# A change to a kernel

A Trainium2 kernel in raw Bass. Each change is traced through the code before it is run; then its result is given, and at the end why.

## The inputs

From the reference program:

~~~python
D_MODEL = 1024
BATCH = 1
SEQ = 1024
DEPTH = 1
MLA_HEADS = 8
Q_LORA_RANK = 256
KV_LORA_RANK = 128
QK_NOPE_DIM = 64
QK_ROPE_DIM = 32
V_HEAD_DIM = 64
ROPE_THETA = 10000.0
Q_BLOCK = 128
SSM_GROUP = 16
SSM_GROUPS = 32
SSM_WIDTH = SSM_GROUP * SSM_GROUPS
SSM_STATE = 64
DT_MIN = 0.001
DT_MAX = 0.1
D_FF = 2816
FFN_RES = 0.5
EPS = 1e-6
N_BRANCH = 2
MAX_POS_OFFSET = 4096
OFF_CQ = 0
OFF_CKV = OFF_CQ + Q_LORA_RANK
OFF_KR = OFF_CKV + KV_LORA_RANK
OFF_U = OFF_KR + QK_ROPE_DIM
OFF_GA = OFF_U + SSM_WIDTH
OFF_GS = OFF_GA + D_MODEL
IN_PROJ = OFF_GS + D_MODEL
kernel_name = "hybrid_mla_s5_macaron_encoder"
~~~

The reference program's inputs, by name, type and shape:

~~~text
x: float32 [1, 1024, 1024]
positions: int32 [1, 1024]
ffn1_norm: float32 [1, 1024]
ffn1_w_gate: float32 [1, 1024, 2816]
ffn1_w_up: float32 [1, 1024, 2816]
ffn1_w_down: float32 [1, 2816, 1024]
mix_norm: float32 [1, 1024]
w_in: float32 [1, 1024, 2976]
q_norm: float32 [1, 256]
w_uq: float32 [1, 256, 768]
kv_norm: float32 [1, 128]
w_ukv: float32 [1, 128, 1024]
w_o_attn: float32 [1, 512, 1024]
ssm_lambda_re: float32 [1, 2, 32, 64]
ssm_lambda_im: float32 [1, 2, 32, 64]
ssm_log_dt: float32 [1, 2, 32]
ssm_b_re: float32 [1, 2, 32, 64, 16]
ssm_b_im: float32 [1, 2, 32, 64, 16]
ssm_c_re: float32 [1, 2, 32, 16, 64]
ssm_c_im: float32 [1, 2, 32, 16, 64]
ssm_d: float32 [1, 512]
w_glu: float32 [1, 512, 1024]
b_glu: float32 [1, 1024]
w_o_ssm: float32 [1, 512, 1024]
w_out: float32 [1, 1024, 1024]
ffn2_norm: float32 [1, 1024]
ffn2_w_gate: float32 [1, 1024, 2816]
ffn2_w_up: float32 [1, 1024, 2816]
ffn2_w_down: float32 [1, 2816, 1024]
final_norm: float32 [1024]
~~~

## The kernel

This version passes the check below. Parts that the changes do not touch are left out, as marked.

~~~python
import math
from contextlib import ExitStack
import numpy as np
import concourse.bass as bass
from concourse import mybir
F32 = mybir.dt.float32
F32R = mybir.dt.float32r
I32 = mybir.dt.int32
ALU = mybir.AluOpType
ACT = mybir.ActivationFunctionType
AX = mybir.AxisListType
def two_pi_parts():
# ... lines 13 to 18 left out
P = 128
SEQ = 1024
D = 1024
F = 2816
ST = SEQ // P
KT = D // P
HALF = 512
# ... lines 26 to 69 left out
    for part in TWO_PI_PARTS:
# ... lines 71 to 73 left out
class ColumnProduct:
    def __init__(self, nc, ctx, tag, w, tiles, rhs_hi, rhs_lo, psum, slot0=0, room=None, S=2):
        sb = lambda n, s, d=F32: ctx.enter_context(nc.sbuf_tensor(f"{tag}_{n}", s, d))
        sem = semaphores(nc, ctx, tag)
        self.K, self.S = w.shape[0] // P, S
# ... lines 79 to 123 left out
class RowProduct:
    def __init__(self, nc, ctx, tag, jobs, lhs, psum):
        sb = lambda n, s, d=F32: ctx.enter_context(nc.sbuf_tensor(f"{tag}_{n}", s, d))
        sem = semaphores(nc, ctx, tag)
        self.jobs, self.lhs, self.psum = jobs, lhs, psum
# ... lines 129 to 141 left out
        for at, cols in parts:
# ... lines 143 to 186 left out
class Norm:
    def __init__(self, nc, ctx, tag, gain, rows, ident, nT_hi, nT_lo, psum, dump):
        sb = lambda n, s, d=F32: ctx.enter_context(nc.sbuf_tensor(f"{tag}_{n}", s, d))
        sem = semaphores(nc, ctx, tag)
        self.gain, self.rows, self.ident = gain, rows, ident
        self.hi, self.lo, self.psum, self.dump = nT_hi, nT_lo, psum, dump
# ... lines 193 to 196 left out
        self.s_xn, self.s_tr, self.s_hi, self.s_lo = map(sem, ("xn", "tr", "nhi", "nlo"))
# ... lines 198 to 244 left out
    def dve_low(self, dve, m):
        part = lambda a: a[:, :, m * P:(m + 1) * P]
        dve.wait_ge(self.s_hi, m + 1)
        dve.tensor_tensor(part(self.lo), self.turned(m), part(self.hi).bitcast(F32), ALU.subtract).then_inc(self.s_lo, 1)
# ... lines 249 to 260 left out
    def act_high(self, act, m):
        act.wait_ge(self.s_tr, m + 1)
        act.copy(self.hi[:, :, m * P:(m + 1) * P], self.turned(m)).then_inc(self.s_hi, 1)
    def pe(self, pe, m):
        pe.wait_ge(self.s_xn, m + 1)
        if m >= 4:
            pe.wait_ge(self.s_lo, m - 1)
# ... lines 268 to 288 left out
QR, KVR, NOPE, ROPE, VH, HEADS = 256, 128, 64, 32, 64, 8
# ... lines 290 to 296 left out
class Tables:
    CHUNK_AT, CHUNKS, PAIR = 35, 16, 2
    def __init__(self, nc, ctx, w, psum, ident, ring_at, tail_at, E_dram, C_dram, kern_dram, lam8_dram):
        sem = semaphores(nc, ctx, "tb")
        at = lambda n, s, where: nc.alloc_sbuf_tensor_at(f"tb_{n}", s, F32, offset=where)
        KB = 1024
# ... lines 303 to 357 left out
    def sync_end(self, sp):
        for n, each in (("out_c", 16), ("out_e", 16), ("out_k", 48)):
            sp.wait_ge(self.s[n], each * self.CHUNKS)
# ... lines 361 to 396 left out
    def scalar(self, act):
# ... lines 398 to 402 left out
        act.copy(self.lam[:], self.turned_lam).then_inc(s["mag"], 1)
# ... lines 404 to 413 left out
        for ch in range(self.CHUNKS):
# ... lines 415 to 420 left out
            act.copy(self.E[:], self.turned_x).then_inc(s["e"], 1)
# ... lines 422 to 425 left out
            act.copy(self.kern[:, :, 0:P], self.kern_out[:, :, 0:P]).then_inc(s["ko"], 1)
            act.copy(self.kern[0:SG, :, P:P + SG], self.kern_out[0:SG, :, P:P + SG]).then_inc(s["ko"], 1)
# ... lines 428 to 431 left out
        add = lambda o, a, b: link(dve.tensor_tensor(o, a, b, ALU.add))
# ... lines 433 to 527 left out
    def gpsimd(self, pool, ch):
        s, g = self.s, slice(self.PAIR * ch, self.PAIR * (ch + 1))
# ... lines 530 to 535 left out
        def outer(o, p0, v0, p1, v1, op, done, i):
            pool.tensor_tensor(o, power(p0), chan(v0), ALU.mult).then_inc(s["free"], 1)
            if i % 2:
                pool.wait_ge(done, 2 * ch + 1)
            elif i:
                pool.wait_ge(s["x"], 2 * ch + 2)
            elif ch:
# ... lines 543 to 545 left out
            pool.tensor_tensor(o, o, self.tmp[:], op).then_inc(done, 1)
# ... lines 547 to 549 left out
        outer(self.X[:, 0], PX[:, 0], Bb[:, 0], PX[:, 1], Bb[:, 1], ALU.subtract, s["x"], 0)
# ... lines 551 to 554 left out
        outer(self.C[:, 1], PC[:, 0], C0[:, 1], PC[:, 1], C0[:, 0], ALU.subtract, s["cc2"], 3)
PAIRS = F // (2 * P)
MATS = 2 * PAIRS
FT = F // P
QUAD = ST // 2
# ... lines 560 to 567 stand in the diff
        sem = semaphores(nc, ctx, tag)
        KB = 1024
        sizes = dict(B_hi=56 * KB, B_lo=56 * KB, A_hi=14 * KB, A_lo=14 * KB, raw=16 * KB, S=8 * KB, ring=8 * KB)
# ... lines 571 to 575 left out
        at = lambda n, s, d, region, off=0: nc.alloc_sbuf_tensor_at(f"{tag}_{n}", s, d, offset=where[region] + off)
        stat = sb("stat", [P, 5, ST])
        B_hi, B_lo = (at(n, [P, PRODUCTS, KH, HALF], F32R, n) for n in ("B_hi", "B_lo"))
        A_hi, A_lo = (at(n, [P, PRODUCTS, KH, P], F32R, n) for n in ("A_hi", "A_lo"))
        raw = [at(f"raw{j}", [P, KT, 2 * P], F32, "raw", 8 * KB * j) for j in range(2)]
        S = at("S", [P, 4, KH, P], F32, "S")
        g, h = (rows[:, 2 * i:2 * i + 2, :].rearrange("p t (a d) -> p (t a) d", a=2) for i in range(2))
        t1, t2, t3 = rows[:, 4, 0:HALF], rows[:, 4, HALF:], rows[:, 5, 0:HALF]
        xn = [at(f"xn_{n}", [P, 2, D], F32, n, 6 * KB) for n in ("A_hi", "A_lo")]
        dump, gb = at("dump", [P, D], F32, "A_lo"), at("gb", [P, D], F32, "ring")
        T = at("T", [P, 4, HALF], F32, "raw", 8 * KB)
        wd_raw = [at(f"wd_raw{k}", [P, D], F32, ("B_hi", "B_lo")[k % 4 // 2], 8 * KB * (k // 4) + 4 * KB * (k % 2)) for k in range(FT)]
# ... lines 588 to 599 stand in the diff
            turns = {"pe": Tables.tensor, "act": Tables.scalar, "dve": Tables.vector}[name](tb, eng) if tb else None
            def go_on(n, q):
                if turns:
                    tb.slot[name] = PRODUCTS * n + q
# ... lines 604 to 607 left out
        s_gain, s_sq, s_xn, s_T, s_tr, s_bhi, s_blo = map(sem, ("gain", "sq", "xn", "T", "tr", "bhi", "blo"))
        s_kept = sem("kept")
        s_raw = [sem(f"raw_in{j}") for j in range(2)]
        s_sum, s_hi, s_lo, s_mm = map(sem, ("sum", "hi", "lo", "mm"))
        s_t1, s_t2, s_t3, s_c22, s_c21, s_c12 = map(sem, ("t1", "t2", "t3", "c22", "c21", "c12"))
# ... lines 613 to 620 stand in the diff
        FINAL = (4, 5, 6, 7, 0, 1, 2, 3)
        weights = [w.rearrange("(k p) f -> p k f", p=P) for w in (w_gate, w_up)]
        bank = lambda b: psum[:, b, :]
# ... lines 624 to 626 left out
        order = [(i, i + QUAD) for i in range(QUAD)]
        unit_bank = lambda q, i: psum[:, 4 * (q % 2) + i, :]
        def tile_done(eng, q, i):
            if i < QUAD - 1:
                eng.wait_ge(s_tile, q * (QUAD - 1) + i + 1)
            else:
                eng.wait_ge(s_unit, (q + 1) * PAIRS)
        @block.sync
        def _(sp):
            def load_matrix(n):
                p, j = n // 2, n % 2
                for t in range(2):
# ... lines 639 to 647 stand in the diff
            sp.dma_start(gb[:], gain.rearrange("(a d) -> a d", a=1).broadcast_to([P, D])).then_inc(s_gain, 16)
            if x is not None:
                for pair in order[1:]:
# ... lines 651 to 655 left out
            sp.wait_ge(s_tr, PRODUCTS * QUAD)
            load_matrix(1)
            if tb:
                tb.sync(sp)
            for p in range(PAIRS):
                for j in range(2):
                    n = 2 * p + j
                    if n + 2 < MATS:
                        sp.wait_ge(s_lo, PRODUCTS * (n + 1))
# ... lines 665 to 692 stand in the diff
                for i, m in enumerate(FINAL):
                    sp.wait_ge(s_y, i + 1)
                    sp.dma_start(finish[1][m * P:(m + 1) * P, :], rows[:, m, :]).then_inc(s_out, 16)
                sp.wait_ge(s_out, 16 * ST)
        @block.scalar
        def _(act):
# ... lines 699 to 705 left out
            def blocks_high(i):
                for q in range(PRODUCTS):
                    act.wait_ge(s_tr, PRODUCTS * i + q + 1)
                    act.copy(B_hi[:, q, :, i * P:(i + 1) * P], blocks(q)).then_inc(s_bhi, 1)
            def high(n, q):
                j = n % 2
                src = (raw[j][:, 0:4, 0:P], S[:, 1], raw[j][:, 4:8, 0:P], S[:, 2], S[:, 0], raw[j][:, 4:8, P:], S[:, 3])[q]
                summed = (0, 2, 0, 3, 1, 0, 4)[q]
                if n:
                    act.wait_ge(s_mm, PRODUCTS * (n - 1) + q + 1)
                elif q >= 3:
                    act.wait_ge(s_tr, PRODUCTS * QUAD)
# ... lines 718 to 721 left out
                act.copy(A_hi[:, q], src).then_inc(s_hi, 1)
            def matrix(n):
# ... lines 724 to 729 left out
                for q in range(PRODUCTS):
                    act.wait_ge(s_mm, PRODUCTS * n + q + 1)
                    if q == 0:
                        if n:
                            act.wait_ge(s_t3, n)
                        elif x is None:
                            act.wait_ge(s_kept, 16)
                        act.copy(t1, bank(a)).then_inc(s_t1, 1)
                    if q == 2 and not j:
                        if p:
                            act.wait_ge(s_h11, p)
# ... lines 741 to 748 stand in the diff
                if v >= 2:
                    act.wait_ge(s_unit, v - 1)
                elif v == 0:
# ... lines 752 to 766 stand in the diff
            norm.root(act, 0, slice(0, 2))
            square(2)
            norm.root(act, 1, slice(2, 4))
            square(3)
            norm.root(act, 2, slice(4, 6))
            norm.root(act, 3, slice(6, 8))
# ... lines 773 to 776 left out
            blocks_high(2)
            blocks_high(3)
            for q in range(3, PRODUCTS):
# ... lines 780 to 805 stand in the diff
                    for m in range(FGROUPS[i].start, FGROUPS[i].stop):
                        final_square(m)
                    last.root(act, i, FGROUPS[i])
        def low_half(eng, n, q):
            j = n % 2
            src = (raw[j][:, 0:4, 0:P], S[:, 1], raw[j][:, 4:8, 0:P], S[:, 2], S[:, 0], raw[j][:, 4:8, P:], S[:, 3])[q]
            eng.wait_ge(s_hi, PRODUCTS * n + q + 1)
            eng.tensor_tensor(A_lo[:, q], src, A_hi[:, q].bitcast(F32), ALU.subtract).then_inc(s_lo, 1)
        @block.vector
        def _(dve):
            def rstd(i):
                norm.inverse(dve, i, slice(2 * i, 2 * i + 2))
            def variance(i):
                dve.wait_ge(s_sq, 2 * i + 2)
                norm.var(dve, i, slice(2 * i, 2 * i + 2))
            def scaled(i):
                for j, m in enumerate(order[i]):
                    if i >= 2:
                        dve.wait_ge(s_tr, PRODUCTS * (i - 1))
                    elif i == 0:
# ... lines 826 to 828 left out
            def blocks_low(i):
                sl = slice(i * P, (i + 1) * P)
                for q in range(PRODUCTS):
                    dve.wait_ge(s_bhi, PRODUCTS * i + q + 1)
                    dve.tensor_tensor(B_lo[:, q, :, sl], blocks(q), B_hi[:, q, :, sl].bitcast(F32), ALU.subtract).then_inc(s_blo, 1)
            def low(n, q):
                low_half(dve, n, q)
            def unit_low(v):
                if v >= UNITS:
                    return
# ... lines 839 to 847 stand in the diff
            scaled(0)
            variance(1)
            rstd(1)
# ... lines 851 to 861 left out
            for q in range(3, PRODUCTS):
                low(0, q)
            def matrix(n):
                p, j = n // 2, n % 2
                a, b, c = banks[j]
                dst = h if j else g
                for q in range(PRODUCTS):
                    dve.wait_ge(s_mm, PRODUCTS * n + q + 1)
                    if q == 1:
# ... lines 871 to 876 stand in the diff
                        dve.tensor_tensor(t3, bank(b), t1, ALU.add).then_inc(s_t3, 1)
# ... lines 878 to 884 stand in the diff
                    if q == 6:
                        dve.wait_ge(s_t2, n + 1)
# ... lines 887 to 931 stand in the diff
                                         op0=ALU.mult, op1=ALU.mult).then_inc(s_y, 1)
# ... lines 933 to 962 stand in the diff
                final_var(1)
                last.inverse(dve, 1, FGROUPS[1])
                final_row(4)
                final_row(5)
                final_var(2)
                last.inverse(dve, 2, FGROUPS[2])
                final_row(6)
                final_row(7)
        @block.gpsimd
        def _(pool):
            def combine(i):
                lo_, hi_ = (xn[i % 2][:, j, :] for j in range(2))
                B11, B21, B12, B22 = lo_[:, 0:HALF], lo_[:, HALF:], hi_[:, 0:HALF], hi_[:, HALF:]
                if i:
                    pool.wait_ge(s_tr, PRODUCTS * i)
                pool.wait_ge(s_xn, 2 * i + 2)
                pool.tensor_tensor(T[:, 0], B12, B11, ALU.subtract).then_inc(s_T, 1)
                pool.tensor_tensor(T[:, 2], B22, B12, ALU.subtract).then_inc(s_T, 1)
                pool.wait_ge(s_T, 4 * i + 1)
                pool.tensor_tensor(T[:, 1], B22, T[:, 0], ALU.subtract).then_inc(s_T, 1)
                pool.wait_ge(s_T, 4 * i + 3)
                pool.tensor_tensor(T[:, 3], B21, T[:, 1], ALU.subtract).then_inc(s_T, 1)
            def sums(n, part=slice(0, 4)):
                r = raw[n % 2]
                A11, A21, A12, A22 = r[:, 0:4, 0:P], r[:, 0:4, P:], r[:, 4:8, 0:P], r[:, 4:8, P:]
                pool.wait_ge(s_raw[n % 2], 32 * (n // 2 + 1))
                for i, (a, b, op, q) in list(enumerate(((A21, A22, ALU.add, 4), (S[:, 0], A11, ALU.subtract, 1),
                                                   (A11, A21, ALU.subtract, 3), (A12, S[:, 1], ALU.subtract, 6))))[part]:
                    if n:
                        pool.wait_ge(s_lo, PRODUCTS * (n - 1) + q + 1)
                    if i in (1, 3):
                        pool.wait_ge(s_sum, 4 * n + (1 if i == 1 else 2))
                    pool.tensor_tensor(S[:, i], a, b, op).then_inc(s_sum, 1)
            combine(0)
            combine(1)
            sums(0)
            combine(2)
# ... lines 1000 to 1047 stand in the diff
                lo_, hi_ = (xn[i % 2][:, j, :] for j in range(2))
                ready = ((s_xn, 2 * i + 1), (s_T, 4 * i + 3), (s_xn, 2 * i + 1), (s_T, 4 * i + 2), (s_T, 4 * i + 1), (s_T, 4 * i + 4), (s_xn, 2 * i + 2))
                for q, src in enumerate((lo_[:, 0:HALF], T[:, 1], lo_[:, HALF:], T[:, 2], T[:, 0], T[:, 3], hi_[:, HALF:])):
                    pe.wait_ge(*ready[q])
                    if i:
                        pe.wait_ge(s_blo, PRODUCTS * (i - 1) + q + 1)
                    for k in range(KH):
                        t = pe.transpose(psum[:, q, k * P:(k + 1) * P], src[:, k * P:(k + 1) * P], ident[:])
                    t.then_inc(s_tr, 1)
            def product(out, q, first, last):
                for k in range(KH):
                    mm = three_passes(pe, out, A_hi[:, q, k, :], A_lo[:, q, k, :], B_hi[:, q, k, :], B_lo[:, q, k, :], first and k == 0, last and k == KH - 1, not first)
                mm.then_inc(s_mm, 1)
            def matrix(p, j, first):
                n = 2 * p + j
                a, b, c = banks[j]
                for q, (out, begin, end) in enumerate(((a, True, True), (b, True, True), (a, False, True), (b, False, True),
                                                       (c, True, True), (b, True, True), (c, False, True))):
                    pe.wait_ge(s_lo, n * PRODUCTS + q + 1)
                    if first and j == 0:
                        pe.wait_ge(s_blo, PRODUCTS * (QUAD - 1) + q + 1)
# ... lines 1069 to 1080 left out
                    if q == 6:
                        pe.wait_ge(s_c22, n + 1)
                    product(bank(out), q, begin, end)
                    tables_on(n, q)
# ... lines 1085 to 1101 stand in the diff
            tables_on = beside(pe, "pe")
            for i in range(QUAD):
                turn(i)
            for j in range(2):
                matrix(0, j, True)
            for p in range(1, PAIRS):
                for j in range(2):
                    matrix(p, j, False)
            if tb:
                pe.wait_ge(tb.s["e"], tb.CHUNKS)
                pe.wait_ge(tb.s["ko"], 2 * tb.CHUNKS)
            for v in range(UNITS):
# ... lines 1114 to 1122 left out
def tools(nc, ctx, tag):
    sb = lambda n, s, d=F32: ctx.enter_context(nc.sbuf_tensor(f"{tag}_{n}", s, d))
    return sb, semaphores(nc, ctx, tag)
def project_phase(nc, w, rows, ident, psum, nT_hi, nT_lo, u, kept, latent_rows, trig_rows, E_dram):
    with Phase(nc) as ctx:
        sb, sem = tools(nc, ctx, "pj")
# ... lines 1129 to 1131 left out
        half = ROPE // 2
        latent = [(0, slice(0, OFF_U)), (OFF_U, slice(OFF_KR + half, OFF_U)), (OFF_U + half, slice(OFF_KR, OFF_KR + half))]
        def lhs(j, k, m):
            sl = slice(m * P, (m + 1) * P) if j == 0 else slice(m, SEQ, T)
# ... lines 1136 to 1147 left out
        def _(sp):
# ... lines 1149 to 1154 left out
            for part, gain in zip(parts, (w["q_norm"], w["kv_norm"])):
                sp.dma_start(gz[:, part], gain[0:1, :].broadcast_to([P, part.stop - part.start])).then_inc(s_gz, 16)
# ... lines 1157 to 1171 left out
        def _(act):
            norm.act(act, lambda e, m: None, lambda m: None)
            for j in range(2):
                for k in range(KT):
                    rp.high(act, j * KT + k)
                    if j == 1 and k == 1:
                        for m in range(ST):
                            rp.wait_bank(act, 0, m)
                            act.copy(zrow[:, m, :], psum[:, m, 0:ZW]).then_inc(rp.read, 1)
# ... lines 1181 to 1194 left out
            for m in range(ST):
                rp.wait_bank(act, 1, m)
                act.copy(u[:, :, m, :], psum[:, m, :].rearrange("p (g i) -> p g i", i=SG)).then_inc(rp.read, 1)
        @block.vector
        def _(dve):
            norm.dve(dve)
            link = Chain(dve, s_zlink)
            for n in range(NU):
# ... lines 1203 to 1213 left out
                if n == KT + 5:
                    dve.wait_ge(s_zsq, 2 * ST)
                    for i, part in enumerate(parts):
                        dve.tensor_scalar(zstat[:, 1, i], zstat[:, 0, i], 1.0 / (part.stop - part.start), EPS, ALU.mult, ALU.add).then_inc(s_zvar, 1)
# ... lines 1218 to 1228 left out
        def _(pe):
            for m in range(ST):
                norm.pe(pe, m)
            pe.wait_ge(norm.s_lo, ST)
            rp.products(pe)
class Gates:
    def __init__(self, nc, ctx, tag, w_in, nT_hi, nT_lo, psum, gates, room):
        sb, sem = tools(nc, ctx, tag)
# ... lines 1237 to 1241 left out
    def store(self, sp, n):
        gp = self.gp
        for half in range(2):
# ... lines 1245 to 1248 left out
            sp.dma_start(self.gates[n * P:(n + 1) * P, half * HALF:(half + 1) * HALF], self.sig[:, half, :]).then_inc(self.out[half], 16)
    def sync(self, sp):
# ... lines 1251 to 1254 left out
        for half in range(2):
            sp.wait_ge(self.out[half], 16 * self.N)
    def sigmoid(self, act, n):
        gp = self.gp
        act.wait_ge(gp.mm_done, n + 1)
        for half in range(2):
            if n:
                act.wait_ge(self.out[half], 16 * n)
            act.activation(self.sig[:, half, :], gp.ps[n % 2][:, half, :], ACT.Sigmoid).then_inc(gp.read[n % 2] if half else self.first, 1)
# ... lines 1264 to 1267 left out
def ssm_phase(nc, w, rows, rows_at, ident, psum, nT_hi, nT_lo, u, gates, kern_dram, C_dram, lam8_dram):
    with Phase(nc) as ctx:
        sb, sem = tools(nc, ctx, "ss")
# ... lines 1271 to 1343 left out
        def _(act):
            def state(q):
# ... lines 1346 to 1348 left out
                act.copy(H[0:64, 1:CH + 1, c, g0:g0 + 4], ps[0:64]).then_inc(s["ec"], 1)
                act.copy(H[64:128, CH:0:-1, c, g0:g0 + 4], ps[64:128]).then_inc(s["ec"], 1)
# ... lines 1351 to 1356 left out
            def forward(b):
# ... lines 1358 to 1363 left out
                for c in range(2):
                    act.copy(Hn[b % 2][0:64, c].rearrange("p g c -> p c g"), H[0:64, 0:CH, c, PB * b:PB * b + PB]).then_inc(s["fw"], 1)
# ... lines 1366 to 1430 left out
def glu_phase(nc, w, ident, psum, y, gates, partial):
    with Phase(nc) as ctx:
        sb, sem = tools(nc, ctx, "gl")
# ... lines 1434 to 1442 left out
        s_b, s_t, s_hi, s_lo, s_sig, s_vhi, s_vlo = map(sem, ("b", "t", "yhi", "ylo", "sig", "vhi", "vlo"))
# ... lines 1444 to 1449 left out
        bank = lambda n: psum[:, 4 + n % 4, :].rearrange("p (t c) -> p t c", t=4)
# ... lines 1451 to 1532 left out
def attention_phase(nc, w, ident, psum, rows_at, latent_rows, trig_rows, aT_hi, aT_lo):
    with Phase(nc) as ctx:
        sb, sem = tools(nc, ctx, "at")
        KD, HALF_R, LAG, SLOTS_P, PARTS = NOPE + ROPE, ROPE // 2, 2, 3, 2
        PROJECT_AT, QUERIES_AT = (0, 1, 4, 5), (2, 3)
        C, S, Rp = slice(64, 96), slice(96, 128), slice(64, 128)
        at = lambda n, s, d, where: nc.alloc_sbuf_tensor_at(f"at_{n}", s, d, offset=rows_at + where)
        KB = 1024
# ... lines 1541 to 1558 left out
        spread, scale = sb("spread", [VH, HALF]), sb("scale", [VH, HALF])
# ... lines 1560 to 1590 left out
        def values_after(g):
            J, part = (g - 4 - LAG) // 4, (g - LAG) % 4
# ... lines 1593 to 1595 left out
        def _(sp):
            for i in range(4):
                sp.dma_start(zrow[:, 2 * i:2 * i + 2, :], latent_rows[2 * i * P:(2 * i + 2) * P, :].rearrange("(m p) z -> p m z", p=P)).then_inc(s_rows[i], 16)
            def load(n):
                if n:
                    sp.wait_ge(s["w_lo"], n)
                nq = n * KD
# ... lines 1603 to 1917 left out
def merge_phase(nc, w, psum, rows, kept, aT_hi, aT_lo, gates, partial):
    with Phase(nc) as ctx:
        sb, sem = tools(nc, ctx, "mg")
        mT_hi, mT_lo = sb("mT_hi", [P, KT, SEQ], F32R), sb("mT_lo", [P, KT, SEQ], F32R)
        gate, part, val = sb("gate", [P, 2, SEQ]), sb("part", [P, 2, SEQ]), sb("val", [P, 2, SEQ])
# ... lines 1923 to 1927 left out
        s_sum, s_hi, s_lo, s_kept = sem("sum"), sem("hi"), sem("lo"), sem("kept")
# ... lines 1929 to 2003 left out
def build(nc, w, out):
    gates = nc.dram_tensor("gates", [2 * D, SEQ], F32, kind="Internal").ap()
    partial = nc.dram_tensor("partial", [D, SEQ], F32, kind="Internal").ap()
    kept = nc.dram_tensor("kept", [SEQ, D], F32, kind="Internal").ap()
# ... lines 2008 to 2012 left out
    hidden = nc.dram_tensor("hidden", [PAIRS, 2, 4, P, HALF], F32, kind="Internal").ap()
    with ExitStack() as ctx:
        rows_at = -(-nc.sbuf_base // 32) * 32
        rows = ctx.enter_context(nc.sbuf_tensor("rows", [P, ST, D], F32))
        ident = ctx.enter_context(nc.sbuf_tensor("ident", [P, P], F32))
        psum = ctx.enter_context(nc.psum_tensor("psum", [P, 8, HALF], F32))
# ... lines 2019 to 2032 left out
        ffn_phase(nc, "f2", w["ffn2_norm"][0], w["ffn2_w_gate"][0], w["ffn2_w_up"][0], w["ffn2_w_down"][0], rows, ident, psum,
                  hidden, kept, finish=(w["final_norm"], out[0]))
# ... lines 2035 to 2037 left out
def rope_const():
    half, at = ROPE // 2, P - 2 * ROPE
# ... lines 2040 to 2058 left out
~~~

## The check

Each version is built for the chip and then run in the instruction-level simulator with its race detector on. The run must end, and the outputs must be finite and agree with the reference within bounds. A version can fail by a data race, a semaphore race, a deadlock, NaN or inf, wrong values, a read of memory that it has not written, or a refusal by the build. The simulator fills memory that was never written with NaN and refuses most reads of bytes that still belong to an earlier tile. The race detector takes semaphore waits and drains, with what follows from them, as order. Queue order serves between TensorE's matmuls and transposes, except in the row-tile case below; on another engine it does not order a compute instruction's write after an earlier compute instruction's read, whatever the distance. It also counts as data races, when nothing orders them, two engines on one PSUM bank and 32-partition quadrant, reads included; two matmuls from different row tiles of one tiling mode into one bank and quadrant; and two Pool instructions in which different Q7 cores both read or both write the same 16 partitions, the cores being counted from each operand's start partition. A wait on an engine's compute instruction covers its earlier compute instructions. Most reads of SBUF or PSUM bytes last written under another tensor's name are refused, padding included.

## Change 1, to the kernel above

~~~diff
--- before.py
+++ after.py
@@ -560,8 +560,9 @@
 KH = KT // 2
 PRODUCTS = 7
 GATE_BANKS, UP_BANKS = (7, 0, 1), (2, 3, 4)
-COMBINED = (1, 3, 4, 5)
-STORED = ((0, 0), (1, 2), (0, 2), (1, 3), (1, 1), (0, 1), (0, 3))
+STORED = ((0, 0), (1, 1), (1, 3), (1, 2), (0, 1), (0, 2), (0, 3))
+WD_BLOCKS = ((0, 0), (0, 0), (0, 1), (0, 0), (0, 0), (1, 0), (1, 1))
+COMBINING = 4
 def ffn_phase(nc, tag, gain, w_gate, w_up, w_down, rows, ident, psum, hidden, residual, x=None, finish=None, tables=None):
     with Phase(nc) as ctx:
         sb = lambda n, s, d=F32: ctx.enter_context(nc.sbuf_tensor(f"{tag}_{n}", s, d))
@@ -588,12 +589,11 @@
         wd = [[at(f"wd{u}{i}", [P, HALF], F32R, "S", 2 * KB * (2 * u + i)) for i in range(2)] for u in range(2)]
         hh = [[at(f"hh{u}{i}", [P, HALF], F32R, "ring", 2 * KB * (2 * u + i)) for i in range(2)] for u in range(2)]
         h_raw = [at(f"h_raw{u}", [P, HALF], F32, "raw", 2 * KB * u) for u in range(8)]
-        tt = [at(f"tt{i}", [P, HALF], F32, "A_hi", 2 * KB * i) for i in range(2)]
-        tu, tv = at("tu", [P, HALF], F32, "A_hi", 4 * KB), at("tv", [P, HALF], F32, "A_hi", 6 * KB)
-        u1, u2 = at("u1", [P, QUAD, HALF], F32, "B_hi", 48 * KB), at("u2", [P, QUAD, HALF], F32, "B_lo", 48 * KB)
+        u1, u5, u7 = at("u1", [P, QUAD, HALF], F32, "B_hi", 48 * KB), at("u5", [P, QUAD, HALF], F32, "B_lo", 48 * KB), at("u7", [P, QUAD, HALF], F32, "A_hi")
         fgain, fdump = (at(n, [P, D], F32, "B_lo", 40 * KB + 4 * KB * i) for i, n in enumerate(("fgain", "fdump")))
         left, right = slice(0, HALF), slice(HALF, D)
         wd_block = lambda i, j, k: wd_raw[k + i * PAIRS][:, (left, right)[j]]
+        wd_of = lambda q, k: wd_block(*WD_BLOCKS[q], k)
         UNITS = PRODUCTS * PAIRS
         tb = Tables(nc, ctx, *tables[:1], psum, ident, where["ring"], tables[1] + 22 * KB, *tables[2:]) if tables else None
         def beside(eng, name):
@@ -613,8 +613,8 @@
         s_g11, s_grest, s_h11, s_h, s_hout = map(sem, ("g11", "grest", "h11", "h", "hout"))
         s_wd, s_hraw = [sem(f"wd_in{i}") for i in range(-(-FT // 4))], [sem(f"h_in{i}") for i in range(8)]
         s_dhi, s_dlo, s_unit, s_tile, s_res, s_hs = map(sem, ("dhi", "dlo", "unit", "tile", "res", "hs"))
-        s_tt, s_tu, s_tv, s_u1, s_u2, s_u3, s_half = map(sem, ("tt", "tu", "tv", "u1", "u2", "u3", "half"))
-        s_o11, s_o22, s_o21, s_o12 = map(sem, ("o11", "o22", "o21", "o12"))
+        s_tt, s_u1, s_u5, s_u7, s_v, s_w, s_gout = map(sem, ("tt", "u1", "u5", "u7", "v", "w", "gout"))
+        s_o11, s_o12, s_o21, s_o22 = map(sem, ("o11", "o12", "o21", "o22"))
         last = Rstd(stat, sem("fvar"), sem("fsqrt"), sem("flink"))
         s_fgain, s_fsq, s_y, s_out = map(sem, ("fgain", "fsq", "y", "out"))
         FGROUPS = (slice(0, 4), slice(4, 6), slice(6, 8))
@@ -639,9 +639,15 @@
                     at = (p + t * PAIRS) * P
                     sp.dma_start(raw[j][:, :, t * P:(t + 1) * P], weights[j][:, :, at:at + P]).then_inc(s_raw[j], 16)
             def store_pair(p):
-                sp.wait_ge(s_hs, 4 * (p + 1))
-                sp.dma_start(hidden[p, 0].rearrange("q f s -> f q s"), h).then_inc(s_hout, 16)
-                sp.dma_start(hidden[p, 1, 1:4].rearrange("q f s -> f q s"), g[:, 1:4]).then_inc(s_hout, 16)
+                sp.wait_ge(s_h, p + 1)
+                sp.dma_start(hidden[p, 0, 0:3].rearrange("q f s -> f q s"), h[:, 0:3]).then_inc(s_hout, 16)
+                sp.wait_ge(s_hs, 4 * p + 3)
+                sp.dma_start(hidden[p, 1, 1:4].rearrange("q f s -> f q s"), g[:, 1:4]).then_inc(s_gout, 16)
+                sp.wait_ge(s_hs, 4 * p + 4)
+                sp.dma_start(hidden[p, 0, 3], h[:, 3]).then_inc(s_hout, 16)
+            def load_unit(v):
+                q, k = v // PAIRS, v % PAIRS
+                sp.dma_start(h_raw[v % 8][:], hidden[(k,) + STORED[q]]).then_inc(s_hraw[v % 8], 16)
             if x is not None:
                 for m in order[0]:
                     sp.dma_start(rows[:, m, :], x[m * P:(m + 1) * P, :]).then_inc(s_x[m], 16)
@@ -665,28 +671,35 @@
                         load_matrix(n + 2)
                     if j == 0 and p:
                         store_pair(p - 1)
+                    if n == MATS - 1:
+                        sp.wait_ge(s_lo, PRODUCTS * MATS)
+                        sp.wait_ge(s_hout, 32 * (PAIRS - 1))
+                        sp.wait_ge(s_gout, 16 * (PAIRS - 1))
+                        for v in range(8):
+                            load_unit(v)
+                        sp.wait_ge(s_mm, PRODUCTS * (MATS - 1) + 1)
+                        for k in range(4):
+                            sp.dma_start(wd_raw[k][:], w_down[k * P:(k + 1) * P, :]).then_inc(s_wd[0], 16)
                     if tb and n >= 6:
                         tb.sync_chunk(sp, n - 6)
-            def load_unit(v):
-                q, k = v // PAIRS, v % PAIRS
-                sp.dma_start(h_raw[v % 8][:], hidden[(k,) + STORED[q]]).then_inc(s_hraw[v % 8], 16)
-            sp.wait_ge(s_hout, 32 * (PAIRS - 1))
-            sp.wait_ge(s_lo, PRODUCTS * MATS)
-            for v in range(8):
-                load_unit(v)
-            for k in range(FT):
+            for k in range(4, FT):
                 if k % 4 == 0:
                     sp.wait_ge(s_mm, PRODUCTS * (MATS - 1) + k // 4 + 1)
                 sp.dma_start(wd_raw[k][:], w_down[k * P:(k + 1) * P, :]).then_inc(s_wd[k // 4], 16)
             store_pair(PAIRS - 1)
-            sp.wait_ge(s_hout, 32 * PAIRS)
-            if tb:
-                tb.sync_end(sp)
+            for v in range(8, 12):
+                sp.wait_ge(s_dlo, 2 * (v - 7))
+                if v == PAIRS - 1:
+                    sp.wait_ge(s_hout, 32 * PAIRS)
+                    sp.wait_ge(s_gout, 16 * PAIRS)
+                load_unit(v)
             for m in range(ST):
                 sp.dma_start(rows[:, m, :], residual[m * P:(m + 1) * P, :]).then_inc(s_res, 16)
             if finish:
                 sp.dma_start(fgain[:], finish[0].rearrange("(a d) -> a d", a=1).broadcast_to([P, D])).then_inc(s_fgain, 16)
-            for v in range(8, UNITS):
+            if tb:
+                tb.sync_end(sp)
+            for v in range(12, UNITS):
                 sp.wait_ge(s_dlo, 2 * (v - 7))
                 load_unit(v)
             if finish:
@@ -741,8 +754,8 @@
                         act.activation(g[:, 0], bank(a), ACT.Silu).then_inc(s_g11, 1)
                     if n + 1 < MATS:
                         high(n + 1, q)
-                    elif q == 4:
-                        unit_high(0)
+                    elif q in (4, 5):
+                        unit_high(q - 4)
                     tables_on(n, q)
             def unit_high(v):
                 q, k = v // PAIRS, v % PAIRS
@@ -752,15 +765,12 @@
                     act.wait_ge(s_lo, PRODUCTS * MATS)
                 act.wait_ge(s_hraw[v % 8], 16 * (v // 8 + 1))
                 act.copy(hh[v % 2][0][:], h_raw[v % 8][:]).then_inc(s_dhi, 1)
-                if q in COMBINED:
-                    act.wait_ge(s_tt, COMBINED.index(q) * PAIRS + k + 1)
-                    src = tt[v % 2][:]
+                if 1 <= q <= COMBINING:
+                    act.wait_ge(s_tt, (q - 1) * PAIRS + k + 1)
                 else:
-                    i, j = ((0, 0), None, (1, 0), None, None, None, (1, 1))[q]
-                    t = k + i * PAIRS
+                    t = k + WD_BLOCKS[q][0] * PAIRS
                     act.wait_ge(s_wd[t // 4], 16 * min(4, FT - t // 4 * 4))
-                    src = wd_block(i, j, k)
-                act.copy(wd[v % 2][0][:], src).then_inc(s_dhi, 1)
+                act.copy(wd[v % 2][0][:], wd_of(q, k)).then_inc(s_dhi, 1)
             tables_on = beside(act, "act")
             square(0)
             square(1)
@@ -780,26 +790,29 @@
                 high(0, q)
             for n in range(MATS):
                 matrix(n)
-            def first_copy(i):
-                tile_done(act, 0, i)
-                act.copy(u1[:, i, :], unit_bank(0, i)).then_inc(s_u1, 1)
+            def keep(q, i):
+                tile_done(act, q, i)
+                dst, done = ((u1, s_u1), (u5, s_u5), (u7, s_u7))[q]
+                act.copy(dst[:, i, :], unit_bank(q, i)).then_inc(done, 1)
             def final_square(i):
                 m = FINAL[i]
                 if m >= QUAD:
-                    act.wait_ge(s_o21, m - QUAD + 1)
+                    act.wait_ge(s_o21, 2 * QUAD + m - QUAD + 1)
+                    act.wait_ge(s_o22, QUAD + m - QUAD + 1)
                 else:
-                    act.wait_ge(s_o12, m + 1)
+                    act.wait_ge(s_o11, QUAD + m + 1)
+                    act.wait_ge(s_o12, QUAD + m + 1)
                 if i:
                     act.wait_ge(s_fsq, i)
                 act.activation(fdump[:], rows[:, m, :], ACT.Square, accum_out=stat[:, 0, i:i + 1]).then_inc(s_fsq, 1)
-            for v in range(1, UNITS):
+            for v in range(2, UNITS):
                 q, k = v // PAIRS, v % PAIRS
                 unit_high(v)
-                if q == 1 and k < QUAD:
-                    first_copy(k)
-                if finish and q == PRODUCTS - 1 and 4 <= k < 8:
-                    final_square(k - 4)
-                if finish and q == PRODUCTS - 1 and k == 8:
+                if 1 <= q <= 3 and k < QUAD:
+                    keep(q - 1, k)
+                if finish and q == PRODUCTS - 1 and 3 <= k < 7:
+                    final_square(k - 3)
+                if finish and q == PRODUCTS - 1 and k == 7:
                     last.root(act, 0, FGROUPS[0])
             if finish:
                 for i in (1, 2):
@@ -839,9 +852,16 @@
                 q, k = v // PAIRS, v % PAIRS
                 dve.wait_ge(s_dhi, 2 * v + 1)
                 dve.tensor_tensor(hh[v % 2][1][:], h_raw[v % 8][:], hh[v % 2][0][:].bitcast(F32), ALU.subtract).then_inc(s_dlo, 1)
-                i, j = ((0, 0), None, (1, 0), None, None, None, (1, 1))[q] or (0, 0)
                 dve.wait_ge(s_dhi, 2 * v + 2)
-                dve.tensor_tensor(wd[v % 2][1][:], tt[v % 2][:] if q in COMBINED else wd_block(i, j, k), wd[v % 2][0][:].bitcast(F32), ALU.subtract).then_inc(s_dlo, 1)
+                dve.tensor_tensor(wd[v % 2][1][:], wd_of(q, k), wd[v % 2][0][:].bitcast(F32), ALU.subtract).then_inc(s_dlo, 1)
+            def pair_sum(p, i):
+                if i == 1:
+                    dve.wait_ge(s_hs, 4 * p + 1)
+                if i == 3:
+                    dve.wait_ge(s_hs, 4 * p + 3)
+                out, a, b, op = ((g[:, 1], h[:, 3], h[:, 1], ALU.add), (g[:, 2], g[:, 1], h[:, 0], ALU.subtract),
+                                 (g[:, 3], h[:, 0], h[:, 3], ALU.subtract), (h[:, 3], h[:, 2], g[:, 2], ALU.subtract))[i]
+                dve.tensor_tensor(out, a, b, op).then_inc(s_hs, 1)
             tables_on = beside(dve, "dve")
             variance(0)
             rstd(0)
@@ -871,6 +891,8 @@
                         dve.wait_ge(s_t1, n + 1)
                         dve.tensor_tensor(t2, bank(b), t1, ALU.add).then_inc(s_t2, 1)
                     if q == 2 and j:
+                        if p:
+                            dve.wait_ge(s_hout, 32 * p)
                         dve.wait_ge(s_g11, p + 1)
                         dve.tensor_tensor(h[:, 0], bank(a), g[:, 0], ALU.mult).then_inc(s_h11, 1)
                     if q == 3:
@@ -878,7 +900,7 @@
                     if q == 4:
                         dve.wait_ge(s_t3, n + 1)
                         if p and not j:
-                            dve.wait_ge(s_hout, 32 * p)
+                            dve.wait_ge(s_gout, 16 * p)
                         dve.tensor_tensor(dst[:, 1], bank(c), t3, ALU.add).then_inc(s_c22, 1)
                     if q == 5:
                         dve.tensor_tensor(dst[:, 2], bank(b), t3, ALU.add).then_inc(s_c21, 1)
@@ -887,45 +909,62 @@
                         dve.tensor_tensor(dst[:, 3], bank(c), t2, ALU.add).then_inc(s_c12, 1)
                     if n + 1 < MATS:
                         low(n + 1, q)
-                    elif q == 4:
-                        unit_low(0)
+                    elif q in (4, 5):
+                        unit_low(q - 4)
+                    if p and not j and q < 2:
+                        pair_sum(p - 1, q + 2)
                     tables_on(n, q)
                 if j:
                     dve.wait_ge(s_grest, p + 1)
                     dve.wait_ge(s_c12, n + 1)
                     dve.tensor_tensor(h[:, 1:4], h[:, 1:4], g[:, 1:4], ALU.mult).then_inc(s_h, 1)
+                    dve.wait_ge(s_h, p + 1)
+                    for i in range(2 if p + 1 < PAIRS else 4):
+                        pair_sum(p, i)
             for n in range(MATS):
                 matrix(n)
-            def into(out, src, done):
+            def into(out, src, done, round_, i):
+                if round_:
+                    dve.wait_ge(done, (round_ - 1) * QUAD + i + 1)
                 dve.scalar_tensor_tensor(out=out, in0=src, scalar=0.5, in1=out, op0=ALU.mult, op1=ALU.add).then_inc(done, 1)
+            low_left, low_right = (lambda i: rows[:, i, left]), (lambda i: rows[:, i, right])
+            high_left, high_right = (lambda i: rows[:, QUAD + i, left]), (lambda i: rows[:, QUAD + i, right])
             def evict(q, i):
-                low_, high_ = rows[:, i, :], rows[:, QUAD + i, :]
                 tile_done(dve, q, i)
                 bank_ = unit_bank(q, i)
-                if q == 1:
+                if q == 3:
                     dve.wait_ge(s_u1, i + 1)
-                    dve.tensor_tensor(u2[:, i, :], bank_, u1[:, i, :], ALU.add).then_inc(s_u2, 1)
-                if q == 2:
-                    if i == 0:
-                        dve.wait_ge(s_res, 16 * ST)
-                    into(low_[:, left], bank_, s_o11)
-                if q == 3:
-                    dve.tensor_tensor(u1[:, i, :], bank_, u1[:, i, :], ALU.add).then_inc(s_u3, 1)
+                    dve.tensor_tensor(u1[:, i, :], bank_, u1[:, i, :], ALU.add).then_inc(s_v, 1)
                 if q == 4:
-                    dve.wait_ge(s_half, 3 * QUAD)
-                    into(high_[:, right], bank_, s_o22)
+                    into(high_left(i), bank_, s_o21, 2, i)
                 if q == 5:
-                    into(high_[:, left], bank_, s_o21)
+                    into(low_left(i), bank_, s_o11, 1, i)
                 if q == 6:
-                    into(low_[:, right], bank_, s_o12)
-            def add_half(n):
-                i, part = n // 3, n % 3
-                if part == 0:
-                    dve.wait_ge(s_u2, i + 1)
-                    into(rows[:, i, right], u2[:, i, :], s_half)
-                else:
-                    dve.wait_ge(s_u3, i + 1)
-                    into(rows[:, QUAD + i, (left, right)[part - 1]], u1[:, i, :], s_half)
+                    into(low_right(i), bank_, s_o12, 1, i)
+            def add_u1(i):
+                if i == 0:
+                    dve.wait_ge(s_res, 16 * ST)
+                dve.wait_ge(s_u1, i + 1)
+                into(low_left(i), u1[:, i, :], s_o11, 0, i)
+            def add_u7_left(i):
+                dve.wait_ge(s_u7, i + 1)
+                into(high_left(i), u7[:, i, :], s_o21, 0, i)
+            def spread(i):
+                dve.wait_ge(s_v, i + 1)
+                dve.wait_ge(s_u5, i + 1)
+                dve.tensor_tensor(u5[:, i, :], u1[:, i, :], u5[:, i, :], ALU.add).then_inc(s_w, 1)
+            def add_v(i):
+                dve.wait_ge(s_v, i + 1)
+                into(high_left(i), u1[:, i, :], s_o21, 1, i)
+            def add_w(i):
+                dve.wait_ge(s_w, i + 1)
+                into(high_right(i), u5[:, i, :], s_o22, 0, i)
+            def add_u7(i):
+                dve.wait_ge(s_u7, i + 1)
+                into(high_right(i), u7[:, i, :], s_o22, 1, i)
+            def add_w_low(i):
+                dve.wait_ge(s_w, i + 1)
+                into(low_right(i), u5[:, i, :], s_o12, 0, i)
             def final_row(i):
                 m = FINAL[i]
                 dve.scalar_tensor_tensor(out=rows[:, m, :], in0=rows[:, m, :], scalar=stat[:, 3, i:i + 1], in1=fgain[:],
@@ -933,30 +972,49 @@
             def final_var(i):
                 dve.wait_ge(s_fsq, FGROUPS[i].stop)
                 last.var(dve, i, FGROUPS[i])
-            def combine(k):
-                dve.tensor_tensor(tv[:], wd_block(0, 1, k), wd_block(0, 0, k), ALU.subtract).then_inc(s_tv, 1)
+            def combine(q, k):
+                if q:
+                    dve.wait_ge(s_tt, (q - 1) * PAIRS + k + 1)
+                if q in (1, 3):
+                    t = k + PAIRS
+                    dve.wait_ge(s_wd[t // 4], 16 * min(4, FT - t // 4 * 4))
+                if q == 2:
+                    dve.wait_ge(s_tt, PAIRS + k + 1)
+                dve.wait_ge(s_dlo, 2 * (q * PAIRS + k + 1))
+                out, a, b = ((wd_block(0, 0, k), wd_block(0, 1, k), wd_block(0, 0, k)), (wd_block(0, 1, k), wd_block(1, 1, k), wd_block(0, 1, k)),
+                             (wd_block(0, 0, k), wd_block(1, 1, k), wd_block(0, 0, k)), (wd_block(0, 0, k), wd_block(1, 0, k), wd_block(0, 0, k)))[q]
+                dve.tensor_tensor(out, a, b, ALU.subtract).then_inc(s_tt, 1)
             for v in range(UNITS):
                 q, k = v // PAIRS, v % PAIRS
-                if q and k < QUAD:
-                    if q > 1:
-                        evict(q - 1, k)
-                if q == 4 and QUAD <= k < QUAD + 6:
-                    for n in (2 * (k - QUAD), 2 * (k - QUAD) + 1):
-                        add_half(n)
-                nq, nk = (v + 2) // PAIRS, (v + 2) % PAIRS
-                if nq == 5:
-                    if nk:
-                        dve.wait_ge(s_tt, COMBINED.index(5) * PAIRS + nk)
-                    combine(nk)
-                unit_low(v + 1)
+                if q >= 4 and k < QUAD:
+                    evict(q - 1, k)
+                if v:
+                    unit_low(v + 1)
+                if q < COMBINING:
+                    combine(q, k)
+                if q == 2 and 4 <= k < 8:
+                    add_u1(k - 4)
+                if q == 3 and 4 <= k < 8:
+                    add_u7_left(k - 4)
+                if q == 4 and 4 <= k < 8:
+                    spread(k - 4)
+                if q == 4 and 7 <= k:
+                    add_v(k - 7)
+                if q == 5 and 4 <= k < 8:
+                    add_w(k - 4)
+                if q == 5 and 7 <= k:
+                    add_u7(k - 7)
+                if q == 6 and 3 <= k < 7:
+                    add_w_low(k - 3)
+                if finish and q == PRODUCTS - 1 and k == 6:
+                    final_var(0)
                 if finish and q == PRODUCTS - 1 and k == 7:
-                    final_var(0)
-                if finish and q == PRODUCTS - 1 and k == 8:
                     last.inverse(dve, 0, FGROUPS[0])
                     dve.wait_ge(s_fgain, 16)
-                if finish and q == PRODUCTS - 1 and k >= 9:
-                    final_row(2 * (k - 9))
-                    final_row(2 * (k - 9) + 1)
+                if finish and q == PRODUCTS - 1 and k >= 8:
+                    final_row(k - 8)
+            if finish:
+                final_row(3)
             for i in range(QUAD):
                 evict(PRODUCTS - 1, i)
             if finish:
@@ -1000,48 +1058,10 @@
             for q in range(3):
                 low_half(pool, 0, q)
             combine(3)
-            def pair_sums(p):
-                pool.wait_ge(s_h, p + 1)
-                pool.tensor_tensor(g[:, 1], h[:, 3], h[:, 1], ALU.add).then_inc(s_hs, 1)
-                pool.tensor_tensor(g[:, 3], h[:, 0], h[:, 3], ALU.subtract).then_inc(s_hs, 1)
-                pool.wait_ge(s_hs, 4 * p + 1)
-                pool.tensor_tensor(g[:, 2], g[:, 1], h[:, 0], ALU.subtract).then_inc(s_hs, 1)
-                pool.wait_ge(s_hs, 4 * p + 3)
-                pool.tensor_tensor(h[:, 3], h[:, 2], g[:, 2], ALU.subtract).then_inc(s_hs, 1)
             for n in range(1, MATS):
-                sums(n, slice(0, 3))
-                if n >= 3 and n % 2:
-                    pair_sums((n - 3) // 2)
-                sums(n, slice(3, 4))
+                sums(n)
                 if tb and n >= 6:
                     tb.gpsimd(pool, n - 6)
-            pair_sums(PAIRS - 1)
-            for q in COMBINED:
-                for k in range(PAIRS):
-                    v, done = q * PAIRS + k, COMBINED.index(q) * PAIRS + k
-                    B11, B12, B21, B22 = (wd_block(i, j, k) for i in range(2) for j in range(2))
-                    if v == PAIRS:
-                        pool.wait_ge(s_mm, PRODUCTS * MATS)
-                        for group in range(len(s_wd)):
-                            pool.wait_ge(s_wd[group], 16 * min(4, FT - group * 4))
-                    if q in (1, 5) and done:
-                        pool.wait_ge(s_tt, done)
-                    if q == 1:
-                        pool.tensor_tensor(tu[:], B22, B12, ALU.subtract).then_inc(s_tu, 1)
-                    if q == 5:
-                        pool.tensor_tensor(tu[:], B21, B22, ALU.subtract).then_inc(s_tu, 1)
-                    pool.wait_ge(s_dlo, 2 * (v - 1))
-                    if q == 1:
-                        pool.wait_ge(s_tu, k + 1)
-                        pool.tensor_tensor(tt[v % 2][:], tu[:], B11, ALU.add).then_inc(s_tt, 1)
-                    if q == 3:
-                        pool.tensor_tensor(tt[v % 2][:], B22, B12, ALU.subtract).then_inc(s_tt, 1)
-                    if q == 4:
-                        pool.tensor_tensor(tt[v % 2][:], B12, B11, ALU.subtract).then_inc(s_tt, 1)
-                    if q == 5:
-                        pool.wait_ge(s_tu, PAIRS + k + 1)
-                        pool.wait_ge(s_tv, k + 1)
-                        pool.tensor_tensor(tt[v % 2][:], tu[:], tv[:], ALU.add).then_inc(s_tt, 1)
         @block.tensor
         def _(pe):
             def turn(i):
@@ -1085,17 +1105,18 @@
             def unit(v):
                 q, k = v // PAIRS, v % PAIRS
                 pe.wait_ge(s_dlo, 2 * v + 2)
-                opened = q not in (2, 3, 6)
                 for i in range(QUAD):
                     if k == 0:
                         if q == 0 and i == QUAD - 1:
                             pe.wait_ge(s_c21, MATS)
                         if q == 1 and i == 0:
                             pe.wait_ge(s_c12, MATS)
-                        if q >= 2:
-                            pe.wait_ge((s_u1, s_u2, s_o11, s_u3, s_o22)[q - 2], i + 1)
+                        if q in (2, 3, 4):
+                            pe.wait_ge((s_u1, s_u5, s_u7)[q - 2], i + 1)
+                        if q in (5, 6):
+                            pe.wait_ge(*((s_v, i + 1), (s_o21, 2 * QUAD + i + 1))[q - 5])
                     mm = three_passes(pe, unit_bank(q, i), hh[v % 2][0][:, i * P:(i + 1) * P], hh[v % 2][1][:, i * P:(i + 1) * P],
-                                      wd[v % 2][0][:], wd[v % 2][1][:], opened and k == 0, k == PAIRS - 1, not opened)
+                                      wd[v % 2][0][:], wd[v % 2][1][:], k == 0, k == PAIRS - 1)
                     if k == PAIRS - 1 and i < QUAD - 1:
                         mm.then_inc(s_tile, 1)
                 mm.then_inc(s_unit, 1)
~~~

### Trace

1. The hunks, in order.
   - STORED is reordered; WD_BLOCKS and COMBINING=4 appear.
   - tt, tu, tv and u2 go. u1 (B_hi+48K), u5 (B_lo+48K) and u7 (A_hi) remain or are new.
   - Semaphores s_v, s_w, s_gout, s_u5 and s_u7 are new.
   - `store_pair` splits into three DMAs. The first units and wd_raw[0..3] load inside n=21.
   - The sp tail moves `tb.sync_end` behind the residual loads.
   - ACT: unit_high(1) runs at q=5, `keep` replaces `first_copy`, and final_square gets new waits.
   - DVE: pair_sum, the `into` rounds, evict, adds and combine.
   - Pool loses pair_sums and combination.
   - PE: `unit` gets new bank waits and every q opens its own group.

2. Is the algebra right? PAIRS=11, MATS=22, UNITS=77. As token-by-feature blocks, h0=M11, h1=M22, h2=M12, h3=M21. Then g1=M21+M22 (S1), g2=S1-M11 (S2), g3=M11-M21 (S3), and h3 becomes M12-S2 (S4). The combines give T1=B12-B11 in block 00, T3=B22-B12 in block 01, then T2=B22-T1 and B21-T2 in block 00. The products are P1, S1·T1, S3·T3, S2·T2, -(P4), M12·B21 and S4·B22. With V=P1+P6 and W=V+P5, the outputs are C11=P1+P2, C21=V+P7-P4, C22=W+P7 and C12=W+P3. add_u1 (q=2) reads u1 before evict(3) overwrites it. The values agree.

3. Are the pair sums ordered? pair_sum 1 waits for 4p+1 and 3 waits for 4p+3, the latter ordering the h3 write after the reads by sums 0 and 2. For p<10, sums 2 and 3 run in the next gate matrix at q=0 and q=1. g1 is rewritten at q=4 after `s_gout, 16 * p`. Sum 3 reads g2, rewritten at q=5; the DVE's `dve.wait_ge(s_t3, n + 1)` at q=4 covers sum 3, as it was issued earlier. h0 is rewritten after `s_hout, 32 * p`, which counts both h DMAs of every pair. This closes on those lines.

4. Does sp deadlock at n=21? It waits for s_lo 154 (the last low runs in DVE matrix 20), s_hout 320 and s_gout 160 (pair 9, stored at n=20), then s_mm 148. PE reaches 148 without units. ACT unit_high(0) at q=4 needs s_wd[0]=64 and s_hraw[0], already issued by then. wd_raw[0..3] occupy bytes 0–8K of B_hi and B_lo, which are product 0's slices; s_mm 148 frees them. Units 8 and 9 use stored pairs; unit 10 waits for s_hout 352 and s_gout 176. No cycle shows in the printed waits; some Tables waits are left out.

5. Are the in-place combines ordered? combine(0,0) waits s_dlo 2, after unit 0's ACT and DVE reads. combine(1,k) waits s_tt k+1, s_dlo 2(12+k) and the upper weight load. combine(3,10) waits s_tt 33 and s_dlo 88. ACT at v=11 needs s_tt 1, at v=54 needs s_tt 44; unit_low follows through s_dhi. The in-place reads and writes close.

6. PSUM. Units q use banks 0–3 or 4–7. q=2, 3, 4 wait for the ACT keeps of q-2, q=5 for s_v, and q=6 for s_o21 from 9 to 12, which is evict(4). Each new q opens with k==0; as the Trainium skill's PSUM page says, a first matmul clears the bank's bits over its quadrants, and here each bank holds one group at a time. Bank 3 waits s_c21 and bank 4 waits s_c12. Nothing collides here.

7. The rounds. s_o21 takes 1–4 from add_u7_left, 5–8 from add_v, 9–12 from evict(4). s_o22 takes add_w then add_u7: at q=5, k=7, add_w(3) precedes add_u7(0), which waits for 1. s_o11 and s_o12 each have two rounds. final_square on rows 4–7 waits for s_o21 9–12 and s_o22 5–8; on rows 0–3 for s_o11 5–8 and s_o12 5–8. These match.

8. What does the residual DMA overwrite? `rows` is 32 KiB per partition. g and h fill rows 0–3, t1 and t2 row 4, and t3 the first half of row 5, ending at 20+2=22 KiB. The Tables call gets `tables[1] + 22 * KB` as `tail_at`. That offset is exactly the end of t3, so tables[1] reads as the start of rows, and the Tables tail as the remaining 10 KiB: half of row 5, and rows 6 and 7. The build call itself is left out.

9. Which waits precede the residual now? s_dlo up to 8, s_hout 352 and s_gout 176. The removed order was `tb.sync_end(sp)` and only then the residual; sync_end waits out_c and out_e to 16·16 and out_k to 48·16. It now follows all eight residual DMAs. Does anything else wait for chunk 15's stores? PE waits `tb.s["e"]` and `tb.s["ko"]`, which are ACT copies, not DMA completions. The s_hout and s_gout semaphores belong to other DMAs. The Trainium skill's DMA page says two DMAs through the same engine are not ordered, and only the completion semaphore is.

10. Could the stored tiles E, C and kern lie in ring instead of tail? Tables is given two SBUF regions through `at`. Ring is overwritten by ACT's hh copies at the end of the matrices, and in the earlier version no printed wait on out_c, out_e or out_k ties those to chunk 15's stores. A store source in ring would have needed another order there, in a version that passes. That leaves tail for the store sources. Allocation lines are left out, so this is an inference.

11. Following it through: sync_chunk(sp, 15) is reached at n=21 and issues the last E, C and kern stores, which read rows beyond 22 KiB. After pair 10's stores, residual DMAs for m=5, 6 and 7 write those bytes in the first FFN, without out_c, out_e or out_k at their final counts. It is a DMA read against a DMA write. Typical timing probably leaves the values right, but the detector takes semaphore waits and drains, with what follows from them, as order.

12. Weighing. The arithmetic, bank reuse, combines and pair stores close on printed waits. unit_high(1) writing ring at q=5 is a smaller open question. The moved sync_end removes the one wait on `out_c`, `out_e` and `out_k` at their final counts between the Tables stores and the residual overwrite, on every schedule. The forecast is a data race, with doubt because the Tables layout is left out.

Verdict before the run: it fails with a data race (chance of passing: 27 in 100).

### Result

The version passed the check. It also gave the right result on a Trainium2 chip.

## Why change 1 passed

A near version failed with a data race:

~~~text
PsumBankConflict: PSUM bank conflict (core 0): DVE READ(psum) and the earlier Activation READ(psum) both use PSUM bank 0, partitions 0-31, and nothing orders them: the earlier instruction is Activation instruction #317 and engine DVE is only synchronized with Activation instructions through #316.
Prior Instruction I-1601 : ACT TensorCopy wait:S[f1_tile]>=1 out=[dt.float32@f1_u1_119_set:[[2048, 128], [1, 512]]] in=[dt.float32@psum_set:[[4096, 128], [1, 512]]]  update:S[f1_u1]++1
[cut]
~~~

From that version to this one:

~~~diff
--- before.py
+++ after.py
@@ -933,10 +933,4 @@
                 tile_done(dve, q, i)
                 bank_ = unit_bank(q, i)
-                if q == 0:
-                    if i == 0:
-                        dve.wait_ge(s_res, 16 * ST)
-                    into(low_left(i), bank_, s_o11, 0, i)
-                if q == 2:
-                    into(high_left(i), bank_, s_o21, 0, i)
                 if q == 3:
                     dve.wait_ge(s_u1, i + 1)
@@ -948,4 +942,12 @@
                 if q == 6:
                     into(low_right(i), bank_, s_o12, 1, i)
+            def add_u1(i):
+                if i == 0:
+                    dve.wait_ge(s_res, 16 * ST)
+                dve.wait_ge(s_u1, i + 1)
+                into(low_left(i), u1[:, i, :], s_o11, 0, i)
+            def add_u7_left(i):
+                dve.wait_ge(s_u7, i + 1)
+                into(high_left(i), u7[:, i, :], s_o21, 0, i)
             def spread(i):
                 dve.wait_ge(s_v, i + 1)
@@ -985,5 +987,5 @@
             for v in range(UNITS):
                 q, k = v // PAIRS, v % PAIRS
-                if q and k < QUAD and q != 2:
+                if q >= 4 and k < QUAD:
                     evict(q - 1, k)
                 if v:
@@ -991,4 +993,8 @@
                 if q < COMBINING:
                     combine(q, k)
+                if q == 2 and 4 <= k < 8:
+                    add_u1(k - 4)
+                if q == 3 and 4 <= k < 8:
+                    add_u7_left(k - 4)
                 if q == 4 and 4 <= k < 8:
                     spread(k - 4)
@@ -1108,6 +1114,6 @@
                         if q in (2, 3, 4):
                             pe.wait_ge((s_u1, s_u5, s_u7)[q - 2], i + 1)
-                        if q in (2, 4, 5, 6):
-                            pe.wait_ge(*((s_o11, i + 1), None, (s_o21, i + 1), (s_v, i + 1), (s_o21, 2 * QUAD + i + 1))[q - 2])
+                        if q in (5, 6):
+                            pe.wait_ge(*((s_v, i + 1), (s_o21, 2 * QUAD + i + 1))[q - 5])
                     mm = three_passes(pe, unit_bank(q, i), hh[v % 2][0][:, i * P:(i + 1) * P], hh[v % 2][1][:, i * P:(i + 1) * P],
                                       wd[v % 2][0][:], wd[v % 2][1][:], k == 0, k == PAIRS - 1)
~~~

Change 1 moves the PSUM evictions of unit groups 1 and 2 from DVE to ACT. A break to look for is two engines reading one bank.

Banks 0–3 after unit group 0 have one reader, ACT in `keep(q - 1, k)`. DVE takes the values from SBUF instead: `add_u1` issues `dve.wait_ge(s_u1, i + 1)` and reads `u1[:, i, :]`; `add_u7_left` does the same with `u7`. `if q >= 4 and k < QUAD` lets DVE read groups 3 to 5, and the closing loop's `evict(PRODUCTS - 1, i)` reads group 6. PE opens groups 2, 3 and 4 after `(s_u1, s_u5, s_u7)[q - 2]`, so ACT's reads end before a bank is rewritten.

In the near version `evict(0, i)` also did `into(low_left(i), bank_, s_o11, 0, i)` behind `tile_done` and, for `i` of 0, the `s_res` wait, neither of which follows ACT's copy. ACT's `f1_u1` copy waits for the same `f1_tile` semaphore, so nothing orders the two reads. The message names that copy, Activation #317 on bank 0, with DVE synchronised only through #316; the DVE side is that `into`, since any later DVE read of bank 0 follows `unit_low`'s `s_dhi` waits, which cover #317. `evict(2, i)` against the u7 copy has the same form, though the message does not name it.

The rule, two engines on one bank and quadrant, reads included, stands in the check and in the Trainium skill's PSUM page, which measured ScalarE and VectorE reads colliding on the chip.

The trace in hindsight. Steps 9 to 12 went wrong: the offsets of step 8 and the printed waits of step 9 hold, but step 9 set aside `s_hout` and `s_gout`, whose last DMAs sp issues after chunk 15's stores and waits for before the residual. Step 11 states as fact that the stores "read rows beyond 22 KiB", which rests only on step 10, and the verdict follows from it. Step 10, "That leaves tail for the store sources", placed E, C and kern by elimination. For ring, the lack of a printed wait was taken to exclude the sources; for tail, the same lack was taken as the race. The printed code shows two regions passed to `Tables` but no offset of a store source, so step 12's "on every schedule" had no ground. The pass shows that no such race was reported.

Step 6 asked when PE may rewrite a bank and whose bits it clears, then wrote "Nothing collides here". It never set ACT's `keep` beside DVE's `evict` as readers. The printed `if q >= 4 and k < QUAD` and `dve.wait_ge(s_u1, i + 1)` answer that question.

The counts in steps 3 to 7 (s_mm 148, s_hout 320 and 352, s_tt 44, s_dlo 88) hold. Step 12's open question about `unit_high(1)` is no reported fault of the passing version.

To carry over. When a change splits PSUM evacuation between two engines, list every reader of each bank, and check that a second consumer reads the SBUF copy behind its semaphore or waits for the first reader. Between two plain DMAs, as here, a moved DMA wait is a data race only when the bytes it guarded are shown to overlap and nothing else orders the accesses.
